# A change to a kernel

A Trainium2 kernel in Tile for eight cores. Each change is traced through the code before it is run; then its result is given, and at the end why.

## The inputs

From the reference program:

~~~python
D_MODEL = 1024
BATCH = 1
SEQ = 1024
DEPTH = 1
D_MIX = D_MODEL
D_CONV = D_MIX // 2
CONV_GROUPS = 8
CONV_WIDTH = 31
D_HGRN = D_MIX - D_CONV
HGRN_HEADS = 4
HGRN_HEAD_DIM = D_HGRN // HGRN_HEADS
HGRN_CHUNK = 64
D_IN = 2 * D_CONV + 4 * D_HGRN
PEER_HEADS = 8
PEER_KEY_DIM = 256
PEER_N_KEYS = 128
PEER_N_EXPERTS = PEER_N_KEYS * PEER_N_KEYS
PEER_TOPK = 16
PEER_BLOCK = 128
EPS = 1e-6
kernel_name = "hybrid_conv_hgrn2_peer_block"
_drawn_inputs = setup_float32
def setup_float32(seed: int = 0) -> dict:
    key = jax.random.key(0)
    ks = jax.random.split(key, 16)
    f32 = jnp.float32
    nrm = lambda k, shp, sc: jax.random.normal(k, shp, f32) * sc
    return {
        "x": jax.random.normal(ks[0], (BATCH, SEQ, D_MODEL), f32),
        "norm_mix_g": 1.0 + nrm(ks[1], (DEPTH, D_MODEL), 0.02),
        "w_in": nrm(ks[2], (DEPTH, D_MODEL, D_IN), D_MODEL ** -0.5),
        "conv_w": nrm(ks[3], (DEPTH, CONV_WIDTH, D_CONV), CONV_WIDTH ** -0.5),
        "conv_b": nrm(ks[4], (DEPTH, D_CONV), 0.02),
        "conv_norm_g": 1.0 + nrm(ks[5], (DEPTH, D_CONV), 0.02),
        "conv_norm_b": nrm(ks[6], (DEPTH, D_CONV), 0.02),
        "hgrn_lb_logits": nrm(ks[7], (DEPTH + 1, D_HGRN), 0.1),
        "hgrn_norm_g": 1.0 + nrm(ks[8], (DEPTH, D_HGRN), 0.02),
        "w_out": nrm(ks[9], (DEPTH, D_MIX, D_MODEL), D_MIX ** -0.5),
        "norm_ffn_g": 1.0 + nrm(ks[10], (DEPTH, D_MODEL), 0.02),
        "peer_w_query": nrm(ks[11], (DEPTH, D_MODEL, PEER_HEADS * PEER_KEY_DIM), D_MODEL ** -0.5),
        "peer_sub_keys": nrm(ks[12], (DEPTH, PEER_HEADS, 2, PEER_N_KEYS, PEER_KEY_DIM // 2),
                             (PEER_KEY_DIM // 2) ** -0.5),
        "peer_u": nrm(ks[13], (DEPTH, PEER_N_EXPERTS, D_MODEL), D_MODEL ** -0.5),
        "peer_v": nrm(ks[14], (DEPTH, PEER_N_EXPERTS, D_MODEL), 0.5),
        "final_norm_g": 1.0 + nrm(ks[15], (D_MODEL,), 0.02),
    }
def setup_float32(seed=0):
    import zlib
    import numpy as np
    out = dict(_drawn_inputs(seed))
    spreads = {}
    factors = {}
    for name, (base, spread) in spreads.items():
        noise = np.random.default_rng([zlib.crc32(name.encode()), seed]).standard_normal(out[name].shape)
        drawn = base * np.exp(spread * noise) if base else spread * noise
        out[name] = __import__('jax').numpy.asarray(drawn.astype(out[name].dtype))
    for name, factor in factors.items():
        out[name] = (out[name] * factor).astype(out[name].dtype)
    return out
def setup_inputs():
    return {k: jnp.asarray(v).astype(jnp.bfloat16) for k, v in setup_float32(0).items()}
~~~

## The kernel

This version passes the check below.

~~~python
import numpy as np
import ml_dtypes
from concourse import bass, mybir
F32 = mybir.dt.float32
BF = mybir.dt.bfloat16
I32 = mybir.dt.int32
AF = mybir.ActivationFunctionType
OP = mybir.AluOpType
AX = mybir.AxisListType
GROUPS = [list(range(8))]
EPS = 1e-6
DBG = {}
def input_shard_spec():
    pair = ("core_a", "core_b")
    every = ("core_a", "core_b", "hbm")
    return {
        "conv_w": (None, None, pair),
        "conv_b": (None, pair),
        "conv_norm_g": (None, pair),
        "conv_norm_b": (None, pair),
        "hgrn_lb_logits": (None, pair),
        "hgrn_norm_g": (None, pair),
        "peer_w_query": (None, None, every),
        "peer_sub_keys": (None, every, None, None, None),
        "peer_u": (None, every, None),
        "peer_v": (None, every, None),
    }
def _consts():
    bf = ml_dtypes.bfloat16
    ident = np.eye(128, dtype=np.float32)
    blk = np.kron(np.eye(2, dtype=np.float32), np.ones((64, 64), np.float32) / 64.0)
    cen = ident - blk
    iota = np.broadcast_to(np.arange(128, dtype=np.float32), (128, 128))
    ones128 = np.full((128, 128), 1.0 / 128, np.float32)
    sel = np.zeros((128, 64), np.float32)
    for r in range(8):
        for a in range(16):
            sel[r * 16 + a, a] = 1.0
            sel[r * 16 + a, 32 + 16 + a] = 1.0
    odd = np.broadcast_to((np.arange(8) % 2).astype(np.float32), (128, 8))
    cb = np.concatenate([ident, blk, cen, iota, ones128, sel, odd], axis=1).astype(bf)
    s = np.arange(128)[:, None]
    t = np.arange(512)[None, :] % 128
    tri = ((s // 64) == (t // 64)) & (s <= t)
    scan = np.broadcast_to((np.arange(512) % 64 != 0).astype(np.float32), (128, 512))
    iota4 = np.broadcast_to(np.arange(128).astype(np.int32), (128, 128))
    return cb, tri.astype(np.uint8), np.ascontiguousarray(scan).astype(bf), np.ascontiguousarray(iota4)
def kernel(tc, ins, outs):
    nc = tc.nc
    x = ins["x"][0]
    out = outs[0][0]
    cb_np, tri_np, scan_np, iota4_np = _consts()
    from contextlib import ExitStack
    es = ExitStack()
    per = es.enter_context(tc.sbuf_pool(name="per", bufs=1))
    xyp = es.enter_context(tc.sbuf_pool(name="xyp", bufs=1))
    m1cm = tc.sbuf_pool(name="m1", bufs=1)
    m1 = m1cm.__enter__()
    ps = es.enter_context(tc.psum_pool(name="ps1", bufs=1))
    def dbg(name, ap, shape, dt):
        if name in DBG:
            d = nc.dram_tensor(name, shape, dt)
            nc.sync.dma_start(out=d[:], in_=ap)
    def bank(shape=None, dt=F32):
        return ps.tile(shape or [128, 512], dt, name="bank", tag="bank", bufs=6)
    nc.scalar.preload_act_table_set("natural_log_exp_and_others")
    epsc = per.tile([128, 2], F32, name="epsc")
    nc.vector.memset(epsc[:, 0:1], EPS)
    nc.vector.memset(epsc[:, 1:2], -0.5)
    def rsqrt(o, i, scale=1.0):
        nc.scalar.activation(o, i, AF.Ln, bias=epsc[: o.shape[0]], scale=scale)
        nc.scalar.activation(o, o, AF.Exp, scale=-0.5)
    pid = nc.sync.partition_id()
    par = pid & 1
    grp64 = pid & 6
    pidv = nc.vector.partition_id()
    cb = per.tile([128, cb_np.shape[1]], BF, name="cb")
    nc.sync.dma_start(out=cb[:], in_=nc.inline_tensor(cb_np, "cbt")[:])
    ident, blk, cen = cb[:, 0:128], cb[:, 128:256], cb[:, 256:384]
    iota, on128, sel = cb[:, 384:512], cb[:, 512:640], cb[:, 640:704]
    flag = per.tile([128, 1], F32, name="flag")
    nc.vector.tensor_copy(flag[:], cb[:, bass.ds(pidv + 704, 1)])
    def stage(name, slot):
        return xyp.tile([128, 1024], BF, name=f"{name}{slot}", offset=2048 * slot)
    xh = [stage("xh", j) for j in range(5)]
    prm = m1.tile([8, 128], BF, name="prm")
    nc.vector.memset(prm[:], 0.0)
    cwr = m1.tile([48, 128], BF, name="cwr")
    nc.vector.memset(cwr[:], 0.0)
    scanm = m1.tile([128, 512], BF, name="scanm")
    trim = m1.tile([128, 512], mybir.dt.uint8, name="trim")
    win = m1.tile([128, 8, 6, 128], BF, name="win")
    wi = ins["w_in"][0].rearrange("(k p) (b q) -> p k b q", p=128, q=512)
    def load_x(j):
        nc.sync.dma_start(out=xh[j][:], in_=x[bass.ds(par * 512 + j * 128, 128), :])
    def load_win(b):
        nc.sync.dma_start(out=win[:, :, b, :], in_=wi[:, :, b, bass.ds(grp64 * 64, 128)])
    def load_prm(r0, nm):
        n = ins[nm].shape[0]
        nc.sync.dma_start(out=prm[r0 : r0 + n, :], in_=ins[nm][:])
    load_x(0)
    grow = m1.tile([1, 1024], BF, name="grow")
    nc.sync.dma_start(out=grow[:], in_=ins["norm_mix_g"][0:1, :])
    nc.sync.dma_start(out=cwr[0:31, :], in_=ins["conv_w"][0])
    nc.sync.dma_start(out=cwr[32:40, :], in_=ins["norm_mix_g"][0].rearrange("(k p) -> k p", p=128))
    nc.sync.dma_start(out=cwr[40:48, :], in_=ins["norm_ffn_g"][0].rearrange("(k p) -> k p", p=128))
    for j in range(1, 4):
        load_x(j)
    load_win(3)
    load_prm(0, "hgrn_lb_logits")
    nc.sync.dma_start(out=xh[4][0:32, :], in_=x[bass.ds(par * 480, 32), :])
    load_win(1)
    load_prm(2, "conv_norm_g")
    load_prm(3, "conv_norm_b")
    load_prm(4, "hgrn_norm_g")
    load_prm(5, "conv_b")
    load_win(0)
    nc.sync.dma_start(out=scanm[:], in_=nc.inline_tensor(scan_np, "scant")[:])
    load_win(2)
    load_win(4)
    nc.sync.dma_start(out=trim[:], in_=nc.inline_tensor(tri_np, "trit")[:])
    load_win(5)
    uts = [per.tile([128, 2, 1024], BF, name="us", tag="wqg", bufs=8) for _ in range(8)]
    wout = m1.tile([128, 8, 1024], BF, name="wout")
    wod = ins["w_out"][0].rearrange("(k p) d -> p k d", p=128)
    xown = m1.tile([128, 1024], BF, name="xown")
    skr = m1.tile([128, 2, 128], BF, name="skr")
    wq = per.tile([128, 8, 256], BF, name="wq")
    iota4 = per.tile([128, 128], I32, name="iota4")
    gfin = per.tile([128, 1024], BF, name="gfin")
    def load_u(i, after=None):
        if after is not None:
            nc.vector.tensor_copy(uts[i][0:1, 0, 0:1], after)
        nc.sync.dma_start(out=uts[i][:], in_=ins["peer_u"][0, i * 256 : i * 256 + 256, :].rearrange("(a p) d -> p a d", a=2))
    def load_wout(i, after=None):
        if after is not None:
            nc.vector.tensor_copy(wout[0:1, 2 * i, 0:1], after)
        nc.sync.dma_start(out=wout[:, 2 * i : 2 * i + 2], in_=wod[:, 2 * i : 2 * i + 2])
    def loads(step, after):
        if step == 0:
            for i in (3, 2, 1, 0):
                load_wout(i)
            nc.sync.dma_start(out=xown[0:64, :], in_=x[bass.ds(pid * 64, 64), :])
            nc.sync.dma_start(out=xown[64:128, :], in_=x[bass.ds(pid * 64 + 512, 64), :])
            load_u(0)
        if step == 1:
            for i in (1, 2, 3):
                load_u(i, after)
            nc.sync.dma_start(out=skr[:], in_=ins["peer_sub_keys"][0, 0].rearrange("p n d -> n p d"))
        if step == 2:
            for i in (4, 5):
                load_u(i, after)
        if step == 3:
            for i in (6, 7):
                load_u(i, after)
            nc.vector.tensor_copy(wq[0:1, 0, 0:1], after)
            nc.sync.dma_start(out=wq[:], in_=ins["peer_w_query"][0].rearrange("(k p) c -> p k c", p=128))
            nc.vector.tensor_copy(iota4[0:1, 0:1], after)
            nc.sync.dma_start(out=iota4[:], in_=nc.inline_tensor(iota4_np, "iota4t")[:])
    loads(0, None)
    uT = per.tile([128, 16, 8, 128], BF, name="uT")
    skT = per.tile([128, 2, 128], BF, name="skT")
    W = 544
    xT = m1.tile([128, 8, W], BF, name="xT")
    xr = m1.tile([128, 8], F32, name="xr")
    def x2(name):
        return m1.tile([128, 1024], BF, name=name, tag="x2", bufs=5)
    cwc = m1.tile([128, 31], F32, name="cwc")
    gm = per.tile([128, 16], F32, name="gm")
    cwd = m1.tile([128, 31, 128], BF, name="cwd")
    def proj(b, p=None, c0=0, c1=512):
        p = p or bank()
        for k in range(8):
            nc.tensor.matmul(p[:, c0:c1], lhsT=win[:, k, b, :], rhs=xT[:, k, 32 + c0 : 32 + c1], start=(k == 0), stop=(k == 7))
        return p
    def t(name, dt=F32, shape=(128, 512)):
        if shape[1] == W or len(shape) == 3:
            return m1.tile(list(shape), dt, name=name)
        if dt == F32:
            return m1.tile([128, 512], F32, name=name, tag="tf", bufs=13)
        return m1.tile([128, 512], BF, name=name, tag="tb", bufs=7)
    def sigmoid_(dst):
        nc.scalar.activation(dst, dst, AF.Exp, scale=-1.0)
        nc.scalar.activation(dst, dst, AF.Ln, bias=1.0)
        nc.scalar.activation(dst, dst, AF.Exp, scale=-1.0)
    LO = -41.0
    tiles = {}
    gmb = []
    def x_stat(j):
        n = 128 if j < 4 else 32
        xs = x2("xs")
        r = xr[0:n, j : j + 1]
        nc.scalar.activation(xs[0:n], xh[j][0:n, :], AF.Square, accum_out=r)
        if j < 4:
            c = 1.0 if j >= 2 else 2.0**-14
            nc.gpsimd.tensor_scalar(r, r, c / 1024, c * EPS, OP.mult, OP.add)
            nc.gpsimd.tensor_tensor(r, r, epsc[0:n, 1:2], OP.pow)
        else:
            nc.scalar.activation(r, r, AF.Ln, bias=epsc[0:n, 0:1], scale=1.0 / 1024)
            nc.scalar.activation(r, r, AF.Exp, scale=-0.5)
        tiles[j] = (n, xs, r)
    def x_norm(j):
        n, xs, r = tiles[j]
        if j < 2:
            for i in range(2):
                cs = slice(i * 512, i * 512 + 512)
                nc.vector.scalar_tensor_tensor(xs[:, cs], xh[j][:, cs], r, gmb[i][:], OP.mult, OP.mult)
        else:
            nc.vector.tensor_scalar(xs[0:n], xh[j][0:n, :], r, None, OP.mult)
        tp = bank([128, 8, 128], BF)
        for k in range(8):
            nc.tensor.transpose(tp[:, k, 0:n], xs[0:n, k * 128 : (k + 1) * 128], ident[0:n, 0:n])
        tiles[j] = (n, tp)
    def x_evac(j):
        n, tp = tiles[j]
        c0 = 32 + j * 128 if j < 4 else 0
        if j < 2:
            nc.scalar.copy(xT[:, :, c0 : c0 + n], tp[:, :, 0:n])
        else:
            nc.vector.tensor_tensor(xT[:, :, c0 : c0 + n], tp[:, :, 0:n], gm[:, 0:8].unsqueeze(2).to_broadcast([128, 8, n]), OP.mult)
    V_, A_ = nc.vector.tensor_copy, nc.scalar.copy
    held = []
    def u_transposes(es_, how, tag="ub"):
        for e, copy in zip(es_, how):
            tp = ps.tile([128, 8, 128], BF, name=tag, tag=tag, bufs=2 if tag == "ub" else 6)
            for k in range(8):
                nc.tensor.transpose(tp[:, k, :], uts[e // 2][:, e % 2, k * 128 : (k + 1) * 128], ident)
            if copy is None:
                held.append((uT[:, e], tp))
            else:
                copy(uT[:, e], tp[:])
    def u_evac(copy):
        dst, tp = held.pop(0)
        copy(dst, tp[:])
    srecv = m1.tile([128, 8, 128], BF, name="srecv")
    ysc = m1.tile([128, 8, 64], BF, name="ysc")
    ysh = m1.tile([128, 8, 64], BF, name="ysh")
    yrc = m1.tile([128, 8, 64], BF, name="yrc")
    yrh = m1.tile([128, 8, 64], BF, name="yrh")
    E_ = mybir.EngineType
    man = tc.manual_schedule(engines={E_.PE, E_.DVE, E_.Activation})
    man.__enter__()
    wu = ps.tile([128, 512], F32, name="ub", tag="ub", bufs=2)
    def warm(n):
        for _ in range(n):
            nc.tensor.matmul(wu[:], lhsT=ident, rhs=cb[:, 0:512], start=True, stop=True)
    for j in range(4):
        x_stat(j)
    warm(2)
    for i in range(2):
        gmb.append(bank())
        nc.tensor.matmul(gmb[i][:], lhsT=on128[0:1, :], rhs=grow[:, i * 512 : i * 512 + 512], start=True, stop=True)
    pp = bank([128, 48], BF)
    nc.tensor.transpose(pp[:], cwr[:], ident[0:48, 0:48])
    nc.vector.tensor_copy(gm[:], pp[:, 32:48])
    warm(5)
    x_norm(0)
    warm(3)
    x_norm(1)
    x_evac(0)
    x_evac(1)
    x_norm(2)
    x_norm(3)
    nc.vector.tensor_copy(cwc[:], pp[:, 0:31])
    for i in range(31):
        nc.gpsimd.tensor_scalar(cwd[:, i, :], cen, cwc[:, i : i + 1], 1.0, OP.mult, OP.mult)
    pf = bank()
    proj(3, pf, 0, 128)
    proj(3, pf, 128, 256)
    x_evac(2)
    x_stat(4)
    ppc = bank([128, 8], BF)
    nc.tensor.transpose(ppc[:], prm[:], ident[0:8, 0:8])
    pgt = bank()
    proj(1, pgt, 0, 128)
    proj(3, pf, 256, 384)
    x_evac(3)
    proj(3, pf, 384, 512)
    proj(1, pgt, 128, 512)
    pc = per.tile([128, 8], F32, name="pc")
    nc.vector.tensor_copy(pc[:], ppc[:])
    cng, cnb, hng = pc[:, 2:3], pc[:, 3:4], pc[:, 4:5]
    sc = m1.tile([128, 8], F32, name="sc")
    lb, oml, cbc = sc[:, 0:1], sc[:, 1:2], sc[:, 4:5]
    nc.vector.tensor_sub(sc[:, 5:6], pc[:, 1:2], pc[:, 0:1])
    cbb = m1.tile([128, 1], BF, name="cbb")
    nc.vector.tensor_copy(cbb[:], pc[:, 5:6])
    nc.scalar.activation(sc[:, 6:7], sc[:, 5:6], AF.Exp)
    zf = t("zf")
    nc.vector.tensor_scalar(zf[:], pf[:], LO, None, OP.max)
    nc.vector.tensor_scalar(sc[:, 6:7], sc[:, 6:7], 1e18, 1e-30, OP.min, OP.max)
    nc.vector.tensor_scalar(sc[:, 7:8], sc[:, 6:7], 1.0, None, OP.add)
    nc.vector.reciprocal(lb, sc[:, 7:8])
    nc.vector.tensor_mul(oml, lb, sc[:, 6:7])
    ef = t("ef")
    nc.scalar.activation(ef[:], zf[:], AF.Exp, scale=-1.0)
    l1 = t("l1")
    nc.scalar.activation(l1[:], ef[:], AF.Ln, bias=1.0)
    lf = t("lf")
    nc.scalar.activation(lf[:], ef[:], AF.Ln, bias=1.0, scale=lb)
    nc.scalar.activation(sc[:, 3:4], oml, AF.Ln)
    one8 = m1.tile([128, 8], F32, name="one8")
    nc.vector.memset(one8[:], 1.0)
    P = t("P", BF)
    nc.gpsimd.memset(P[:], 0.0)
    x_norm(4)
    pa = proj(0)
    et = t("et", F32, (128, W))
    nc.vector.tensor_scalar(et[:, 32:W], pgt[:], LO, None, OP.max)
    x_evac(4)
    zl = t("zl")
    nc.vector.tensor_add(zl[:], zf[:], l1[:])
    nc.vector.tensor_sub(lf[:], lf[:], l1[:])
    bc = t("bc")
    nc.vector.tensor_tensor_scan(bc[:], scanm[:], lf[:], 0.0, OP.mult, OP.add)
    sigmoid_(et[:, 32:W])
    ph = bank([128, 3, 32])
    for b in range(2):
        for k in range(8):
            nc.tensor.matmul(ph[:, b, :], lhsT=win[:, k, b, :], rhs=xT[:, k, 0:32], start=(k == 0), stop=(k == 7))
    nc.tensor.matmul(ph[:, 2, 0:1], lhsT=cen, rhs=cbb[:], start=True, stop=True)
    pv = proj(4)
    pq = proj(2)
    nc.vector.tensor_scalar(et[:, 0:32], ph[:, 1, :], LO, None, OP.max)
    sigmoid_(et[:, 0:32])
    vT = t("vT", BF)
    nc.scalar.copy(vT[:], pv[:])
    b3 = bc[:].rearrange("p (n t) -> p n t", t=64)
    d = t("d")
    nc.vector.tensor_tensor(d[:].rearrange("p (n t) -> p n t", t=64), b3, b3[:, :, 31:32].to_broadcast([128, 8, 64]), OP.subtract)
    nc.vector.tensor_scalar(d[:], d[:], -80.0, 80.0, OP.max, OP.min)
    nc.vector.tensor_add(zl[:], zl[:], d[:])
    Kt = t("Kt", BF)
    nc.scalar.activation(Kt[:], zl[:], AF.Exp, scale=-1.0, bias=sc[:, 3:4])
    hc = t("hc", BF, (128, W))
    nc.vector.tensor_mul(hc[:, 32:W], pa[:], et[:, 32:W])
    nc.vector.scalar_tensor_tensor(hc[:, 0:32], ph[:, 0, :], flag[:], et[:, 0:32], OP.mult, OP.mult)
    nc.vector.tensor_copy(cbc, ph[:, 2, 0:1])
    sm = m1.tile([128, 8, 8], F32, name="sm")
    blast, bmid = b3[:, :, 63], b3[:, :, 31]
    a_, m_, md_, cs_, am_, tmp_, rho = (sm[:, i, :] for i in range(7))
    nc.vector.tensor_sub(tmp_, blast, bmid)
    vp = bank([128, 4, 128], BF)
    for j in range(4):
        nc.tensor.transpose(vp[:, j, :], vT[:, j * 128 : (j + 1) * 128], ident)
    V = t("V", BF, (128, 4, 128))
    nc.scalar.copy(V[:], vp[:])
    nc.scalar.activation(m_, tmp_, AF.Exp)
    nc.scalar.activation(a_, blast, AF.Exp)
    nc.scalar.activation(md_, bmid, AF.Exp)
    kp = bank([128, 4, 128], BF)
    for j in range(4):
        nc.tensor.transpose(kp[:, j, :], Kt[:, j * 128 : (j + 1) * 128], ident)
    KT = t("KT", BF, (128, 4, 128))
    nc.vector.tensor_copy(KT[:], kp[:])
    nc.vector.tensor_mul(rho[:, 1:8], md_[:, 1:8], m_[:, 0:7])
    eq = t("eq")
    nc.vector.tensor_scalar(eq[:], pq[:], LO, None, OP.max)
    nc.scalar.activation(eq[:], eq[:], AF.Exp, scale=-1.0)
    nc.scalar.activation(eq[:], eq[:], AF.Ln, bias=1.0)
    cps = [None, None]
    def conv(h, j0, j1):
        for j in range(j0, j1):
            nc.tensor.matmul(cps[h][:], lhsT=cwd[:, j, :], rhs=hc[:, 2 + j + 256 * h : 258 + j + 256 * h], start=(j == 0), stop=(j == 30))
    sqc, rc, ec = t("sqc", BF), t("rc"), t("ec")
    halves = [slice(0, 256), slice(256, 512)]
    def conv_stat(h):
        cs = halves[h]
        nc.scalar.activation(sqc[:, cs], cps[h][:], AF.Square, bias=cbc)
    def conv_norm(h):
        cs = halves[h]
        vc = bank([128, 256])
        nc.tensor.matmul(vc[:], lhsT=blk, rhs=sqc[:, cs], start=True, stop=True)
        nc.scalar.activation(rc[:, cs], vc[:], AF.Ln, bias=epsc[:, 0:1])
        nc.scalar.activation(rc[:, cs], rc[:, cs], AF.Exp, scale=-0.5)
    def conv_norm2(h):
        cs = halves[h]
        nc.vector.scalar_tensor_tensor(rc[:, cs], cps[h][:], cbc, rc[:, cs], OP.add, OP.mult)
        nc.vector.tensor_scalar(rc[:, cs], rc[:, cs], cng, cnb, OP.mult, OP.add)
        nc.vector.tensor_scalar(ec[:, cs], rc[:, cs], LO, None, OP.max)
    def conv_out(h):
        nc.vector.tensor_mul(ysc[:, 4 * h : 4 * h + 4].rearrange("p s i -> p (s i)"), rc[:, halves[h]], ec[:, halves[h]])
    cps[0] = bank([128, 256])
    conv(0, 0, 5)
    ce, co = bank([128, 4, 128]), bank([128, 4, 128])
    for j in range(4):
        nc.tensor.matmul(ce[:, j, :], lhsT=KT[0:64, j, :], rhs=V[0:64, j, :], start=True, stop=True)
        nc.tensor.matmul(co[:, j, :], lhsT=KT[64:128, j, :], rhs=V[64:128, j, :], start=True, stop=True)
    S = m1.tile([128, 8, 128], F32, name="S")
    nc.vector.tensor_copy(S[:, 0, :], ce[:, 0, :])
    for n in range(1, 8):
        nc.vector.scalar_tensor_tensor(S[:, n, :], S[:, n - 1, :], rho[:, n : n + 1], (co if n % 2 else ce)[:, n // 2, :], OP.mult, OP.add)
    ssend = m1.tile([128, 128], BF, name="ssend")
    nc.vector.tensor_scalar(ssend[:], S[:, 7, :], m_[:, 7:8], None, OP.mult)
    cc1 = tc.collective(replica_groups=GROUPS, shared_outs=[srecv[:], yrc[:], yrh[:]], sems=3)
    cc = cc1.__enter__()
    inc = cc.remote_dma_broadcast_einops(srecv[:], ssend[:], remote_sem=cc.sems[0], repeat="R p f -> S p R f")
    cc.wait_inc(cc.sems[0], inc, acquire=[srecv[:]])
    Sb = m1.tile([128, 7, 128], BF, name="Sb")
    nc.gpsimd.tensor_tensor(Sb[:], S[:, 0:7, :], rho[:, 1:8].unsqueeze(2).to_broadcast([128, 7, 128]), OP.mult)
    nc.vector.tensor_sub(eq[:], d[:], eq[:])
    nc.scalar.activation(eq[:], eq[:], AF.Exp)
    loads(1, ssend[0:1, 0:1])
    nc.vector.memset(cs_[:, 0:1], 1.0)
    nc.vector.tensor_tensor_scan(cs_[:, 1:8], a_[:, 0:7], one8[:, 0:7], 1.0, OP.mult, OP.mult)
    nc.vector.scalar_tensor_tensor(am_, cs_, flag[:], md_, OP.mult, OP.mult)
    Qt = t("Qt", BF)
    nc.vector.tensor_mul(Qt[:], pq[:], eq[:])
    pg = proj(5)
    conv(0, 5, 27)
    sg = t("sg")
    nc.vector.tensor_scalar(sg[:], pg[:], LO, None, OP.max)
    sigmoid_(sg[:])
    scp = bank([128, 4, 128])
    for j in range(4):
        sl = slice(j * 128, (j + 1) * 128)
        nc.tensor.matmul(scp[:, j, :], lhsT=Kt[:, sl], rhs=Qt[:, sl], start=True, stop=True)
    conv(0, 27, 31)
    nc.vector.copy_predicated(P[:], trim[:], scp[:].rearrange("p j s -> p (j s)"))
    Qx = t("Qx", BF)
    nc.vector.tensor_tensor(
        Qx[:].rearrange("p (n t) -> p n t", t=64), Qt[:].rearrange("p (n t) -> p n t", t=64),
        am_.unsqueeze(2).to_broadcast([128, 8, 64]), OP.mult)
    conv_stat(0)
    op_ = bank()
    cps[1] = bank([128, 256])
    conv(1, 0, 4)
    for j in range(4):
        sl = slice(j * 128, (j + 1) * 128)
        nc.tensor.matmul(op_[:, sl], lhsT=V[:, j, :], rhs=P[:, sl], start=(j == 0), stop=False, skip_group_check=True)
    for n in range(1, 8):
        sl = slice(n * 64, (n + 1) * 64)
        nc.tensor.matmul(op_[:, sl], lhsT=Sb[:, n - 1, :], rhs=Qt[:, sl], start=False, stop=False, skip_group_check=True)
    og = t("og")
    nc.vector.scalar_tensor_tensor(og[:], pg[:], hng, sg[:], OP.mult, OP.mult)
    conv_norm(0)
    conv(1, 4, 6)
    sin = m1.tile([128, 128], BF, name="sin")
    nc.vector.tensor_copy(sin[:], srecv[:, bass.ds(pidv & 6, 1), :].rearrange("p a f -> p (a f)"))
    nc.tensor.matmul(op_[:], lhsT=sin[:], rhs=Qx[:], start=False, stop=True, skip_group_check=True)
    so = t("so", BF)
    nc.scalar.activation(so[:], op_[:], AF.Square)
    conv(1, 6, 10)
    vo = ps.tile([128, 512], F32, name="ub", tag="ub", bufs=2)
    nc.tensor.matmul(vo[:], lhsT=on128, rhs=so[:], start=True, stop=True)
    nc.vector.tensor_mul(og[:], og[:], op_[:])
    conv_norm2(0)
    ro = t("ro")
    nc.scalar.activation(ro[:], vo[:], AF.Ln, bias=epsc[:, 0:1])
    nc.scalar.activation(ro[:], ro[:], AF.Exp, scale=-0.5)
    nc.vector.tensor_mul(ysh[:].rearrange("p s i -> p (s i)"), og[:], ro[:])
    inc = cc.remote_dma_broadcast_einops(yrh[:], ysh[:], remote_sem=cc.sems[1], rearrange="R p S f -> S p R f")
    cc.wait_inc(cc.sems[1], inc, acquire=[yrh[:]])
    loads(2, ysh[0:1, 0, 0:1])
    sigmoid_(ec[:, halves[0]])
    conv_out(0)
    conv(1, 10, 31)
    conv_stat(1)
    u_transposes([0], [None])
    conv_norm(1)
    conv_norm2(1)
    u_transposes([1], [None])
    sigmoid_(ec[:, halves[1]])
    u_evac(V_)
    conv_out(1)
    inc = cc.remote_dma_broadcast_einops(yrc[:], ysc[:], remote_sem=cc.sems[2], rearrange="R p S f -> S p R f")
    cc.wait_inc(cc.sems[2], inc, acquire=[yrc[:]])
    loads(3, ysc[0:1, 0, 0:1])
    cc1.__exit__(None, None, None)
    u_evac(A_)
    h1 = per.tile([128, 1024], F32, name="h1")
    st = per.tile([128, 16], F32, name="st")
    wps = [bank(), bank()]
    for ct, yv in ((1, yrh), (0, yrc)):
        if ct == 0:
            u_transposes([2, 3], [V_, A_], "ub")
            u_transposes([4, 5, 6], [V_, V_, A_], "bank")
        for hf in range(2):
            for g in range(4):
                nc.tensor.matmul(
                    wps[hf][:], lhsT=yv[:, 2 * g : 2 * g + 2, :].rearrange("p r i -> p (r i)"),
                    rhs=wout[:, ct * 4 + g, hf * 512 : hf * 512 + 512], start=(ct == 1 and g == 0), stop=(ct == 0 and g == 3))
    junk = x2("junk")
    xn2 = x2("xn2")
    u_transposes([7, 8], [None, None], "ub")
    for hf in range(2):
        cs = slice(hf * 512, hf * 512 + 512)
        nc.vector.tensor_add(h1[:, cs], wps[hf][:], xown[:, cs])
        nc.scalar.activation(junk[:, cs], h1[:, cs], AF.Square, accum_out=st[:, hf : hf + 1])
    nc.vector.tensor_scalar(st[:, 3:4], st[:, 0:1], 1.0 / 1024, EPS, OP.mult, OP.add)
    u_evac(V_)
    nc.scalar.activation(st[:, 2:3], st[:, 1:2], AF.Ln, bias=st[:, 3:4], scale=1.0 / 1024)
    nc.scalar.activation(st[:, 2:3], st[:, 2:3], AF.Exp, scale=-0.5)
    xn2T = per.tile([128, 4, 8, 32], BF, name="xn2T")
    xall = [xyp.tile([128, 8, 2, 8, 32], BF, name=f"xall{i}", offset=8192 * i) for i in range(2)]
    nc.scalar.mul(xn2[:, 512:1024], h1[:, 512:1024], st[:, 2:3])
    nc.vector.tensor_scalar(xn2[:, 0:512], h1[:, 0:512], st[:, 2:3], None, OP.mult)
    xps = []
    for hf in range(2):
        xps.append(bank([128, 4, 128], BF))
        for k in range(4):
            nc.tensor.transpose(xps[hf][:, k, :], xn2[:, (hf * 4 + k) * 128 : (hf * 4 + k + 1) * 128], ident)
    for i in range(4):
        for hf in range(2):
            nc.vector.tensor_tensor(
                xn2T[:, i, hf * 4 : hf * 4 + 4, :], xps[hf][:, :, i * 32 : i * 32 + 32],
                gm[:, 8 + 4 * hf : 12 + 4 * hf].unsqueeze(2).to_broadcast([128, 4, 32]), OP.mult)
    u_evac(A_)
    tp = bank([128, 2, 128], BF)
    for i in range(2):
        nc.tensor.transpose(tp[:, i, :], skr[:, i, :], ident)
    V_(skT[:], tp[:])
    u_transposes([9, 10, 11], [A_, V_, V_], "ub")
    man.__exit__(None, None, None)
    m1cm.__exit__(None, None, None)
    NS = 8
    cc2 = tc.collective(replica_groups=GROUPS, shared_outs=[xh_[:] for xh_ in xall], sems=3)
    cc = cc2.__enter__()
    for i, sl in enumerate([slice(0, 1), slice(1, 2), slice(0, 2)]):
        dst, src = (xall[0], xn2T[:, sl]) if i < 2 else (xall[1], xn2T[:, 2:4])
        inc = cc.remote_dma_broadcast_einops(
            dst[:, :, sl].rearrange("p r a k t -> p r (a k t)"), src.rearrange("p a k t -> p (a k t)"),
            remote_sem=cc.sems[i], repeat="R p f -> S p R f")
        cc.wait_inc(cc.sems[i], inc, acquire=[dst[:, :, sl]])
    cc2.__exit__(None, None, None)
    m2 = es.enter_context(tc.sbuf_pool(name="m2", bufs=1))
    wk = es.enter_context(tc.sbuf_pool(name="wk", bufs=2))
    oh = es.enter_context(tc.sbuf_pool(name="oh", bufs=8))
    v = m2.tile([128, 16, 1024], BF, name="v")
    nc.vector.tensor_copy(gfin[0:1, 0:1], xall[1][0:1, 0, 0, 0, 0:1])
    nc.sync.dma_start(out=gfin[:], in_=ins["final_norm_g"][:].partition_broadcast(128))
    for e in range(8):
        nc.vector.tensor_copy(v[0:1, 2 * e, 0:1], xall[1][0:1, 0, 0, 0, 0:1])
        nc.sync.dma_start(
            out=v[:, 2 * e : 2 * e + 2, :], in_=ins["peer_v"][0, e * 256 : e * 256 + 256, :].rearrange("(a p) d -> p a d", a=2))
    def k4(name, shape, dt):
        return wk.tile(shape, dt, name=name, tag="k4", bufs=3)
    def k2(name, shape, dt):
        return wk.tile(shape, dt, name=name, tag="k2", bufs=4)
    UB = 12
    trecv = m2.tile([128, 8, 3, 16], BF, name="trecv")
    grecv = [per.tile([128, 8, 16, 16], BF, name="grecv", tag="wqg", bufs=8) for s in range(NS)]
    act = m2.tile([128, 16, 8, 128], BF, name="act")
    gsl = [None]
    def weights(n, cc):
        s, b = n // 4, n % 4
        if b == 0:
            gsl[0] = k4("gs", [128, 128, 16], BF)
        gs = gsl[0]
        gp = ps.tile([128, 4, 128], F32, name="ub", tag="ub", bufs=2)
        for i in range(4):
            tt = s * 16 + b * 4 + i
            A = oh.tile([128, 128], BF, name="ohP" if i % 2 else "ohA")
            B = oh.tile([128, 128], BF, name="ohB")
            (nc.gpsimd if i % 2 else nc.vector).tensor_scalar(A[:], iota, trT[:, 0, tt : tt + 1], None, OP.is_equal)
            nc.vector.tensor_scalar(B[:], iota, trT[:, 1, tt : tt + 1], trT[:, 2, tt : tt + 1], OP.is_equal, OP.mult)
            nc.tensor.matmul(gp[:, i, :], lhsT=B[:], rhs=A[:], start=True, stop=True)
        nc.scalar.copy(gs[:, :, b * 4 : b * 4 + 4], gp[:].rearrange("p t c -> p c t"))
        if b == 3:
            inc = cc.remote_dma_broadcast_einops(
                grecv[s][:].rearrange("p r e t -> p r (e t)"), gs[:].rearrange("p (s e) t -> p s (e t)", s=8),
                remote_sem=cc.sems[1 + s], rearrange="R p S f -> S p R f")
            cc.wait_inc(cc.sems[1 + s], inc, acquire=[grecv[s][:]])
    def experts(e, hf):
        up = bank([128, 8, 2, 32])
        for k in range(8):
            nc.tensor.matmul(up[:], lhsT=uT[:, e, k, :], rhs=xall[hf][:, :, :, k, :], start=(k == 0), stop=(k == 7))
        nc.scalar.activation(act[:, e, :, hf * 64 : hf * 64 + 64], up[:].rearrange("p r a t -> p r (a t)"), AF.Gelu)
    def gated(s):
        H = wk.tile([128, 16, 128], BF, name="H", bufs=2)
        for e in range(0, 16, 4):
            nc.vector.tensor_tensor(
                H[:, e : e + 4, :].rearrange("p e (r t) -> p e r t", t=16), act[:, e : e + 4, :, s * 16 : s * 16 + 16],
                grecv[s][:, :, e : e + 4, :].rearrange("p r e t -> p e r t"), OP.mult)
        return H
    def combine(s, H, hf, ys):
        yp = bank()
        for e in range(16):
            nc.tensor.matmul(yp[:], lhsT=H[:, e, :], rhs=v[:, e, hf * 512 : hf * 512 + 512], start=(e == 0), stop=(e == 15))
        nc.scalar.copy(ys[:, hf * 512 : hf * 512 + 512], yp[:])
    def send(s, ys, cols, cc, sem):
        inc = cc.remote_dma_broadcast_einops(yr[s][:, cols], ys[:, cols], remote_sem=sem, rearrange="R (S a) d -> S (R a) d")
        cc.wait_inc(sem, inc, acquire=[yr[s][:, cols]])
    class Finish:
        def __init__(self, i, u, src, o0, o1):
            self.i, self.u, self.src, self.o0, self.o1 = i, u, src, o0, o1
            n = 16 if src == [2 * u] else 32
            self.rows = slice(32 * u, 32 * u + n)
            self.h = k4("hfin", [128, 1024], F32)
            self.fs = k2("fs", [128, 1024], BF)
        def half(self, hf):
            rows, h = self.rows, self.h
            n = rows.stop - rows.start
            cs = slice(hf * 512, hf * 512 + 512)
            fp = bank()
            for i, s in enumerate(self.src):
                nc.tensor.matmul(fp[rows, :], lhsT=sel[:, i * 32 : i * 32 + n], rhs=yr[s][:, cs], start=(i == 0), stop=(i == len(self.src) - 1))
            nc.vector.tensor_add(h[rows, cs], fp[rows, :], h1[rows, cs])
            c = 4 + hf
            nc.scalar.activation(self.fs[rows, cs], h[rows, cs], AF.Square, accum_out=st[rows, c : c + 1])
            if hf == 0:
                nc.vector.tensor_scalar(st[rows, 6:7], st[rows, 4:5], 1.0 / 1024, EPS, OP.mult, OP.add)
        def end(self, cc, sem):
            rows, h, fs, i = self.rows, self.h, self.fs, self.i
            nc.vector.tensor_mul(h[rows, 0:512], h[rows, 0:512], gfin[rows, 0:512])
            nc.scalar.activation(st[rows, 7:8], st[rows, 5:6], AF.Sqrt, bias=st[rows, 6:7], scale=1.0 / 1024)
            nc.vector.reciprocal(st[rows, 8:9], st[rows, 7:8])
            nc.scalar.mul(fs[rows, 0:512], h[rows, 0:512], st[rows, 8:9])
            nc.vector.scalar_tensor_tensor(fs[rows, 512:1024], h[rows, 512:1024], st[rows, 8:9], gfin[rows, 512:1024], OP.mult, OP.mult)
            o0, o1 = self.o0, self.o1
            inc = cc.remote_dma_broadcast_einops(fr[i][:].rearrange("r p f -> p r f"), fs[o0:o1], remote_sem=sem, repeat="R p f -> S p R f")
            cc.wait_inc(sem, inc, acquire=[fr[i][:]])
            nc.sync.dma_start(
                out=out.rearrange("(g r i) d -> g r i d", g=2, r=8)[o0 // 64, :, o0 % 64 : o0 % 64 + o1 - o0], in_=fr[i][:])
    cc2 = tc.collective(replica_groups=GROUPS, shared_outs=[trecv[:]] + [g[:] for g in grecv], sems=NS + 1)
    cc = cc2.__enter__()
    man = tc.manual_schedule(engines={mybir.EngineType.PE})
    man.__enter__()
    qT = k4("qT", [128, 2, 8, 128], BF)
    sall = [k4("sall", [128, 8, 128], I32) for _ in range(2)]
    def queries(q, hf, a=None):
        a = slice(0, 2) if a is None else slice(a, a + 1)
        n = 32 * (a.stop - a.start)
        qp = bank([128, 8, a.stop - a.start, 32])
        for k in range(8):
            nc.tensor.matmul(qp[:], lhsT=wq[:, k, q * 128 : q * 128 + 128], rhs=xall[hf][:, :, a, k, :], start=(k == 0), stop=(k == 7))
        t0 = hf * 64 + a.start * 32
        (nc.vector.tensor_copy if q else nc.scalar.copy)(qT[:, q, :, t0 : t0 + n], qp[:].rearrange("p r a t -> p r (a t)"))
    def scores(c):
        sp = bank([128, 4, 128])
        for i in range(4):
            nc.tensor.matmul(sp[:, i, :], lhsT=qT[:, i % 2, 2 * c + i // 2, :], rhs=skT[:, i % 2, :], start=True, stop=True)
        nc.vector.scalar_tensor_tensor(
            sall[c // 2][:, c % 2 * 4 : c % 2 * 4 + 4, :], sp[:].bitcast(I32), -128,
            iota4[:].unsqueeze(1).to_broadcast([128, 4, 128]), OP.bitwise_and, OP.bitwise_or)
    for a in range(2):
        for q in range(2):
            queries(q, 0, a)
    for q in range(2):
        queries(q, 1)
    experts(0, 0)
    for c in range(4):
        scores(c)
    top = m2.tile([128, 16, 16], F32, name="top")
    for hp in range(16):
        sv = sall[hp // 8][:, hp % 8, :].bitcast(F32)
        nc.vector.max(top[:, hp, 0:8], sv)
        mr = wk.tile([128, 128], F32, name="mr")
        nc.vector.match_replace(mr[:], top[:, hp, 0:8], sv, -3.0e38)
        nc.vector.max(top[:, hp, 8:16], mr[:])
    t4 = top[:].rearrange("p (h q) a -> p h q a", q=2)
    ti = top[:].bitcast(I32).rearrange("p (h q) a -> p h q a", q=2)
    c1 = m2.tile([128, 8, 16], I32, name="c1")
    c2 = m2.tile([128, 8, 16], I32, name="c2")
    nc.vector.tensor_scalar(c1[:], ti[:, :, 0, :], 127, 7, OP.bitwise_and, OP.logical_shift_left)
    nc.vector.tensor_scalar(c2[:], ti[:, :, 1, :], 127, None, OP.bitwise_and)
    mx = m2.tile([128, 8], F32, name="mx")
    nc.vector.tensor_add(mx[:], t4[:, :, 0, 0], t4[:, :, 1, 0])
    s1m = m2.tile([128, 8, 16], F32, name="s1m")
    nc.vector.scalar_tensor_tensor(s1m[:], t4[:, :, 0, :], -0.25, mx[:].unsqueeze(2).to_broadcast([128, 8, 16]), OP.add, OP.subtract)
    NC = 50
    cand = m2.tile([128, 8, NC], F32, name="cand")
    code = m2.tile([128, 8, NC], I32, name="code")
    o = 0
    for a0, na, nb in [(0, 1, 16), (1, 1, 8), (2, 1, 5), (3, 1, 4), (4, 1, 3), (5, 3, 2), (8, 8, 1)]:
        n = na * nb
        ov = lambda tl: tl[:, :, o : o + n].rearrange("p h (a b) -> p h a b", b=nb)
        A = lambda tl: tl[:, :, a0 : a0 + na].unsqueeze(3).to_broadcast([128, 8, na, nb])
        B = lambda tl: tl[:, :, 0:nb].unsqueeze(2).to_broadcast([128, 8, na, nb])
        nc.vector.tensor_tensor(ov(cand), A(s1m), B(t4[:, :, 1, :]), OP.add)
        nc.vector.tensor_tensor(ov(code), A(c1), B(c2), OP.bitwise_or)
        o += n
    assert o == NC
    cp_ = m2.tile([128, 8, NC], I32, name="cp_")
    nc.vector.scalar_tensor_tensor(
        cp_[:].rearrange("p a b -> p (a b)"), cand[:].rearrange("p a b -> p (a b)").bitcast(I32), -16384,
        code[:].rearrange("p a b -> p (a b)"), OP.bitwise_and, OP.bitwise_or)
    top2 = m2.tile([128, 8, 16], F32, name="top2")
    for h in range(8):
        sv = cp_[:, h, :].bitcast(F32)
        nc.vector.max(top2[:, h, 0:8], sv)
        mr = wk.tile([128, NC], F32, name="mr2")
        nc.vector.match_replace(mr[:], top2[:, h, 0:8], sv, -3.0e38)
        nc.vector.max(top2[:, h, 8:16], mr[:])
    ii = m2.tile([128, 2, 128], I32, name="ii")
    tf = top2[:].bitcast(I32).rearrange("p h k -> p (h k)")
    nc.vector.tensor_scalar(ii[:, 0, :], tf, 16383, 7, OP.bitwise_and, OP.logical_shift_right)
    nc.vector.tensor_scalar(ii[:, 1, :], tf, 127, None, OP.bitwise_and)
    ex = m2.tile([128, 8, 16], F32, name="ex")
    quarter = m2.tile([128, 1], F32, name="quarter")
    nc.vector.memset(quarter[:], 0.25)
    nc.scalar.activation(ex[:], top2[:], AF.Exp, bias=quarter[:])
    sm8 = m2.tile([128, 8], F32, name="sm8")
    nc.vector.tensor_reduce(sm8[:], ex[:], AX.X, OP.add)
    nc.vector.reciprocal(sm8[:], sm8[:])
    trio = m2.tile([128, 8, 3, 16], BF, name="trio")
    nc.vector.tensor_copy(trio[:, :, 0:2, :].rearrange("p r i k -> p i r k"), ii[:].rearrange("p i (r k) -> p i r k", k=16))
    nc.vector.tensor_tensor(trio[:, :, 2, :], ex[:], sm8[:].unsqueeze(2).to_broadcast([128, 8, 16]), OP.mult)
    inc = cc.remote_dma_broadcast_einops(
        trecv[:].rearrange("p r i k -> p r (i k)"), trio[:].rearrange("p r i k -> p r (i k)"), remote_sem=cc.sems[0], rearrange="R p S f -> S p R f")
    cc.wait_inc(cc.sems[0], inc, acquire=[trecv[:]])
    trc = m2.tile([128, 3, 8, 16], BF, name="trc")
    nc.vector.tensor_copy(trc[:], trecv[:].rearrange("p r i k -> p i r k"))
    for h in range(1, UB):
        experts(h // 2, h % 2)
        if h in (1, 3, 5, 7):
            u_transposes([12 + h // 2], [A_ if h in (1, 5) else V_], "ub")
    tp3 = bank([128, 3, 128], BF)
    for i in range(3):
        nc.tensor.transpose(tp3[:, i, :], trc[:, i].rearrange("p r k -> p (r k)"), ident)
    trT = m2.tile([128, 3, 128], F32, name="trT")
    nc.vector.tensor_copy(trT[:], tp3[:])
    b = 0
    for h in range(UB, 32):
        experts(h // 2, h % 2)
        while b < 32 and b < (h - UB) * 1.75:
            weights(b, cc)
            b += 1
    while b < 32:
        weights(b, cc)
        b += 1
    man.__exit__(None, None, None)
    cc2.__exit__(None, None, None)
    yr = [xyp.tile([128, 1024], BF, name=f"yr{s}", offset=2048 * s) for s in range(NS)]
    fr = [nc.dram_tensor(f"fr{u}", [8, 32 if u < 3 else 16, 1024], BF) for u in range(5)]
    cc2 = tc.collective(replica_groups=GROUPS, shared_outs=[y[:] for y in yr] + [f_[:] for f_ in fr], sems=NS + 6)
    cc = cc2.__enter__()
    fsem = cc.sems[NS + 1 :]
    full = slice(0, 1024)
    with tc.manual_schedule(engines={mybir.EngineType.PE}):
        H = gated(0)
        for s in range(NS - 1):
            Hn = gated(s + 1)
            ys = k2("ys", [128, 1024], BF)
            combine(s, H, 0, ys)
            combine(s, H, 1, ys)
            send(s, ys, full, cc, cc.sems[s])
            H = Hn
            if s >= 2 and s % 2 == 0:
                u = s // 2 - 1
                f = Finish(u, u, [s - 2, s - 1], 32 * u, 32 * u + 32)
                f.half(0)
                f.half(1)
                f.end(cc, fsem[u])
        s = NS - 1
        ys = k2("ys", [128, 1024], BF)
        combine(s, H, 0, ys)
        send(s, ys, slice(0, 512), cc, cc.sems[s])
        combine(s, H, 1, ys)
        send(s, ys, slice(512, 1024), cc, cc.sems[s + 1])
        f3 = Finish(3, 3, [6], 96, 112)
        f4 = Finish(4, 3, [6, 7], 112, 128)
        f3.half(0)
        f3.half(1)
        f4.half(0)
        f3.end(cc, fsem[3])
        f4.half(1)
        f4.end(cc, fsem[4])
    cc2.__exit__(None, None, None)
    es.close()
~~~

## The check

Each version is built for the chip and then run in the instruction-level simulator with its race detector on. The run must end, and the outputs must be finite and agree with the reference within bounds. A version can fail by a data race, a semaphore race, a deadlock, NaN or inf, wrong values, a read of memory that it has not written, or a refusal by the build. The simulator fills memory that was never written with NaN and refuses most reads of bytes that still belong to an earlier tile. Tile gives a tile its slot at its first write; tiles of one tag take their slots in the order in which the code first writes them, while other ready work may be reordered; a deadlock over slots is found when the kernel is built.

## Change 1, to the kernel above

~~~diff
--- before.py
+++ after.py
@@ -125,7 +125,7 @@
     wod = ins["w_out"][0].rearrange("(k p) d -> p k d", p=128)
     xown = m1.tile([128, 1024], BF, name="xown")
     skr = m1.tile([128, 2, 128], BF, name="skr")
-    wq = per.tile([128, 8, 256], BF, name="wq")
+    wq = per.tile([128, 8, 256], BF, name="wq", tag="H", bufs=2)
     iota4 = per.tile([128, 128], I32, name="iota4")
     gfin = per.tile([128, 1024], BF, name="gfin")
     def load_u(i, after=None):
@@ -534,7 +534,7 @@
         nc.sync.dma_start(
             out=v[:, 2 * e : 2 * e + 2, :], in_=ins["peer_v"][0, e * 256 : e * 256 + 256, :].rearrange("(a p) d -> p a d", a=2))
     def k4(name, shape, dt):
-        return wk.tile(shape, dt, name=name, tag="k4", bufs=3)
+        return wk.tile(shape, dt, name=name, tag="k4", bufs=4)
     def k2(name, shape, dt):
         return wk.tile(shape, dt, name=name, tag="k2", bufs=4)
     UB = 12
@@ -550,7 +550,7 @@
         gp = ps.tile([128, 4, 128], F32, name="ub", tag="ub", bufs=2)
         for i in range(4):
             tt = s * 16 + b * 4 + i
-            A = oh.tile([128, 128], BF, name="ohP" if i % 2 else "ohA")
+            A = oh.tile([128, 128], BF, name="ohP" if i % 2 else "ohA", bufs=10 if i % 2 else 8)
             B = oh.tile([128, 128], BF, name="ohB")
             (nc.gpsimd if i % 2 else nc.vector).tensor_scalar(A[:], iota, trT[:, 0, tt : tt + 1], None, OP.is_equal)
             nc.vector.tensor_scalar(B[:], iota, trT[:, 1, tt : tt + 1], trT[:, 2, tt : tt + 1], OP.is_equal, OP.mult)
@@ -567,17 +567,18 @@
             nc.tensor.matmul(up[:], lhsT=uT[:, e, k, :], rhs=xall[hf][:, :, :, k, :], start=(k == 0), stop=(k == 7))
         nc.scalar.activation(act[:, e, :, hf * 64 : hf * 64 + 64], up[:].rearrange("p r a t -> p r (a t)"), AF.Gelu)
     def gated(s):
-        H = wk.tile([128, 16, 128], BF, name="H", bufs=2)
+        H = per.tile([128, 16, 128], BF, name="H", tag="H", bufs=2)
         for e in range(0, 16, 4):
             nc.vector.tensor_tensor(
                 H[:, e : e + 4, :].rearrange("p e (r t) -> p e r t", t=16), act[:, e : e + 4, :, s * 16 : s * 16 + 16],
                 grecv[s][:, :, e : e + 4, :].rearrange("p r e t -> p e r t"), OP.mult)
         return H
-    def combine(s, H, hf, ys):
+    def combine(s, H, cs, ys):
         yp = bank()
+        n = cs.stop - cs.start
         for e in range(16):
-            nc.tensor.matmul(yp[:], lhsT=H[:, e, :], rhs=v[:, e, hf * 512 : hf * 512 + 512], start=(e == 0), stop=(e == 15))
-        nc.scalar.copy(ys[:, hf * 512 : hf * 512 + 512], yp[:])
+            nc.tensor.matmul(yp[:, 0:n], lhsT=H[:, e, :], rhs=v[:, e, cs], start=(e == 0), stop=(e == 15))
+        nc.scalar.copy(ys[:, cs], yp[:, 0:n])
     def send(s, ys, cols, cc, sem):
         inc = cc.remote_dma_broadcast_einops(yr[s][:, cols], ys[:, cols], remote_sem=sem, rearrange="R (S a) d -> S (R a) d")
         cc.wait_inc(sem, inc, acquire=[yr[s][:, cols]])
@@ -588,22 +589,24 @@
             self.rows = slice(32 * u, 32 * u + n)
             self.h = k4("hfin", [128, 1024], F32)
             self.fs = k2("fs", [128, 1024], BF)
-        def half(self, hf):
+        def part(self, cs):
             rows, h = self.rows, self.h
-            n = rows.stop - rows.start
-            cs = slice(hf * 512, hf * 512 + 512)
+            m, n = cs.stop - cs.start, rows.stop - rows.start
             fp = bank()
             for i, s in enumerate(self.src):
-                nc.tensor.matmul(fp[rows, :], lhsT=sel[:, i * 32 : i * 32 + n], rhs=yr[s][:, cs], start=(i == 0), stop=(i == len(self.src) - 1))
-            nc.vector.tensor_add(h[rows, cs], fp[rows, :], h1[rows, cs])
-            c = 4 + hf
-            nc.scalar.activation(self.fs[rows, cs], h[rows, cs], AF.Square, accum_out=st[rows, c : c + 1])
-            if hf == 0:
-                nc.vector.tensor_scalar(st[rows, 6:7], st[rows, 4:5], 1.0 / 1024, EPS, OP.mult, OP.add)
+                nc.tensor.matmul(fp[rows, 0:m], lhsT=sel[:, i * 32 : i * 32 + n], rhs=yr[s][:, cs], start=(i == 0), stop=(i == len(self.src) - 1))
+            nc.vector.tensor_add(h[rows, cs], fp[rows, 0:m], h1[rows, cs])
+            sq, acc = st[rows, 9:10], st[rows, 6:7]
+            nc.scalar.activation(self.fs[rows, cs], h[rows, cs], AF.Square, accum_out=sq)
+            if cs.start == 0:
+                nc.vector.tensor_scalar(acc, sq, 1.0 / 1024, EPS, OP.mult, OP.add)
+                nc.vector.tensor_mul(h[rows, cs], h[rows, cs], gfin[rows, cs])
+            elif cs.stop < 1024:
+                nc.vector.scalar_tensor_tensor(acc, sq, 1.0 / 1024, acc, OP.mult, OP.add)
+            else:
+                nc.scalar.activation(st[rows, 7:8], sq, AF.Sqrt, bias=acc, scale=1.0 / 1024)
         def end(self, cc, sem):
             rows, h, fs, i = self.rows, self.h, self.fs, self.i
-            nc.vector.tensor_mul(h[rows, 0:512], h[rows, 0:512], gfin[rows, 0:512])
-            nc.scalar.activation(st[rows, 7:8], st[rows, 5:6], AF.Sqrt, bias=st[rows, 6:7], scale=1.0 / 1024)
             nc.vector.reciprocal(st[rows, 8:9], st[rows, 7:8])
             nc.scalar.mul(fs[rows, 0:512], h[rows, 0:512], st[rows, 8:9])
             nc.vector.scalar_tensor_tensor(fs[rows, 512:1024], h[rows, 512:1024], st[rows, 8:9], gfin[rows, 512:1024], OP.mult, OP.mult)
@@ -723,38 +726,40 @@
     cc2.__exit__(None, None, None)
     yr = [xyp.tile([128, 1024], BF, name=f"yr{s}", offset=2048 * s) for s in range(NS)]
     fr = [nc.dram_tensor(f"fr{u}", [8, 32 if u < 3 else 16, 1024], BF) for u in range(5)]
-    cc2 = tc.collective(replica_groups=GROUPS, shared_outs=[y[:] for y in yr] + [f_[:] for f_ in fr], sems=NS + 6)
+    cc2 = tc.collective(replica_groups=GROUPS, shared_outs=[y[:] for y in yr] + [f_[:] for f_ in fr], sems=NS + 7)
     cc = cc2.__enter__()
-    fsem = cc.sems[NS + 1 :]
+    fsem = cc.sems[NS + 2 :]
     full = slice(0, 1024)
     with tc.manual_schedule(engines={mybir.EngineType.PE}):
         H = gated(0)
+        lo, hi = slice(0, 512), slice(512, 1024)
         for s in range(NS - 1):
             Hn = gated(s + 1)
             ys = k2("ys", [128, 1024], BF)
-            combine(s, H, 0, ys)
-            combine(s, H, 1, ys)
+            combine(s, H, lo, ys)
+            combine(s, H, hi, ys)
             send(s, ys, full, cc, cc.sems[s])
             H = Hn
             if s >= 2 and s % 2 == 0:
                 u = s // 2 - 1
                 f = Finish(u, u, [s - 2, s - 1], 32 * u, 32 * u + 32)
-                f.half(0)
-                f.half(1)
+                f.part(lo)
+                f.part(hi)
                 f.end(cc, fsem[u])
         s = NS - 1
         ys = k2("ys", [128, 1024], BF)
-        combine(s, H, 0, ys)
-        send(s, ys, slice(0, 512), cc, cc.sems[s])
-        combine(s, H, 1, ys)
-        send(s, ys, slice(512, 1024), cc, cc.sems[s + 1])
         f3 = Finish(3, 3, [6], 96, 112)
         f4 = Finish(4, 3, [6, 7], 112, 128)
-        f3.half(0)
-        f3.half(1)
-        f4.half(0)
-        f3.end(cc, fsem[3])
-        f4.half(1)
+        parts = [lo, slice(512, 768), slice(768, 1024)]
+        for i, cs in enumerate(parts):
+            combine(s, H, cs, ys)
+            send(s, ys, cs, cc, cc.sems[s + i])
+            if i == 0:
+                f3.part(lo)
+                f3.part(hi)
+                f3.end(cc, fsem[3])
+        for cs in parts:
+            f4.part(cs)
         f4.end(cc, fsem[4])
     cc2.__exit__(None, None, None)
     es.close()
~~~

### Trace

1. Hunks in order.
 - `wq` moves to tag `"H"`, `bufs=2`, in `per`.
 - `k4` goes from 3 to 4 slots in `wk`.
 - Tag `ohP` goes from 8 to 10 slots; `ohA` stays at 8.
 - `gated` takes `H` from `per`, tag `"H"`, instead of `wk`.
 - `combine` takes a column slice and writes `yp[:, 0:n]`.
 - `half` becomes `part`, with `st` columns 6, 7, 9; the `gfin` multiply and the Sqrt leave `end`.
 - Semaphores go from NS+6 to NS+7, and `fsem` starts at NS+2.
 - The last step runs three column parts, with `f3` between them.

2. Tag `"H"`: do the shapes agree? `wq` is 8·256·2 = 4096 bytes per partition and `H` is 16·128·2 = 4096. Slots by first write: `wq` 0, H(0) 1, H(1) 0, H(2) 1, and so on. H(1) needs `wq` released. Its last readers are the `queries` matmuls, which stand in PE order before `experts(0, 0)` and so long before any `gated`. H(2) is requested at s=1, after `combine(0, ...)` has been issued at s=0. No slot cycle is formed.

3. Space, since SBUF in this kernel is nearly full. The Trainium skill's SBUF page gives 224 KiB active less 16 KiB of descriptor scratch, about 208 KiB, which is 212992 bytes per partition. Small tiles are rounded to 32 bytes.

 `per` after the change: `epsc` 32, `cb` 712·2 = 1424 (1440), `flag` 32, `wqg` 8·4096 = 32768, `H` 2·4096 = 8192, `iota4` 512, `gfin` 2048, `uT` 32768, `skT` 512, `gm` 64, `pc` 32, `h1` 4096, `st` 64, `xn2T` 2048. Sum 84608. Before it was 80512.

 `xyp`: `xall` reaches 8192 + 8192 = 16384, and `yr` reaches the same.

4. The second half, with `m2`, `wk`, `oh` open.
 `m2`: `v` 32768, `act` 32768, `trecv`, `trio`, `trc` 3·768, `top` 1024, `c1`, `c2` 1024, `mx`, `quarter`, `sm8` 96, `s1m` 512, `cand`, `code`, `cp_` 4800, `top2` 512, `ii` 1024, `ex` 512, `trT` 1536. Sum 78880.
 `wk` before: `k4` 12288, `k2` 8192, `H` 8192, `mr` 1024, `mr2` 448; sum 30144. After: 30144 − 8192 + 4096 = 26048.
 `oh`: 6144 before, 6656 after.
 Before: 80512 + 16384 + 78880 + 30144 + 6144 = 212064. After: 84608 + 16384 + 78880 + 26048 + 6656 = 212576. That is 416 below 212992, so this half fits, and the extra `k4` slot is paid for by `wq` sharing with `H`.

5. Does the first half fit too? There `m1` is open on top of `per` and `xyp`, and `wk` does not exist yet, so removing `H` from `wk` saves nothing.
 `m1`: `prm` 256, `cwr` 256, `scanm` 1024, `trim` 512, `win` 12288, `grow` 2048, `wout` 16384, `xown` 2048, `skr` 512, `xT` 8·544·2 = 8704, `xr` 32, `x2` 5·2048 = 10240, `cwc` 128, `cwd` 31·128·2 = 7936, `tf` 13·2048 = 26624, `tb` 7·1024 = 7168, `srecv` 2048, `ysc`/`ysh`/`yrc`/`yrh` 4096, `sc`/`cbb`/`one8` 96, `et` 2176, `hc` 1088, `sm` 256, `V` and `KT` 2048, `S` 4096, `ssend` 256, `Sb` 1792, `sin` 256.
 Running: 2048 through `trim`, 14336, 16384, 32768, 34816, 35328, 44032, 44064, 54304, 54432, 62368, 88992, 96160, 98208, 102304, 102400, 104576, 105664, 105920, 107968, 112064, 112320, 114112, 114368.
 Before: 80512 + 16384 + 114368 = 211264, below 212992 by 1728. After: 84608 + 16384 + 114368 = 215360, above it by 2368.

6. Can the second `H` slot escape that sum? `per` is entered before `xyp` and `m1`, and `m1cm.__exit__` comes only after all the mixing code. `wq` is written inside that region, so the tag with its two slots belongs to `per` while `m1` is open. If pool space were taken slot by slot only at first write, the second slot (first written by H(0)) and `gfin` would come after `m1`; the live bytes would then be at most 215360 − 6144 = 209216, which fits. The printed lines do not show how the pool reserves. `per` below two further pools suggests a fixed extent that counts every slot.

7. `combine` and `part` operands. `yp[:, 0:256]` stays inside one 2 KiB bank, and `v[:, e, cs]` is in range. `fp[rows, 0:m]` keeps its start partitions at 32u, with `f3` on 96:112 and `f4` on 96:128. `st` has 16 columns, so column 9 exists; it is written by `accum_out=sq` before each read.

8. The statistics. For `[lo, hi]`: `acc` = sq/1024 + EPS, then Sqrt(sq/1024 + acc). For three parts the middle trip adds sq/1024 onto `acc`. The `elif` takes 512:768 and the `else` takes 768:1024, because `cs.stop` is 1024. The in-place `gfin` multiply of columns 0:512 follows the Square that reads them; Tile tracks that write after read. `end` scales 0:512 and multiplies 512:1024 by `gfin` once. The arithmetic is the same as before.

9. `f3` and `f4` share `st` rows 96:112. `f3.end` stands wholly before `f4.part(lo)`, and its reads of columns 7 and 8 are tracked against the later writes. `gfin` was loaded before the experts.

10. Semaphores: s=7 uses `cc.sems[7]`, `[8]`, `[9]`; `fsem` is 10 to 14, five entries, indices 0 to 4 used. 8 + 7 = 15 covers them, and each has one increment source.

11. Order at the end: `f3.part(lo)` on PE needs yr[6], sent at s=6 before anything of s=7. No send waits for a later one. Tag `k2` by first write: ys(7), `f3.fs`, `f4.fs`, with older tiles releasing after their sends; four slots suffice. `k4` with four holds `f3.h` and `f4.h` easily. The one-hot tiles take a constant `bufs` per name.

12. Weighing: the numerics, semaphores and slot order close. What stays open is the first half's space, 215360 against 212992, with the passing version at 211264 and 212064 in its two halves, both just under the same limit. If `per` reserves both `H` slots from the start, the build refuses the kernel for lack of space, and it does so before any simulation. Only slot-by-slot reservation would let it through. The refusal is the likelier forecast.

Verdict before the run: the build refuses it (chance of passing: 40 in 100).

### Result

The version was refused by the build.

~~~text
ValueError: Not enough space for pool "m1" with 111.6875 kb per partition, max_allocated=0 in MemoryType.SB. There was 109.21875 kb per partition left
Pool allocated at kernel.py:58
~~~

## Trying a fix

Steps 5 and 6 found this: "m1" needs 111.6875 kb (114368 bytes) and 109.21875 kb (111840) is left, 2528 bytes short. The repair must keep the second `H` slot out of `per` while `m1` is open; placing it in `wk` preserves the sharing with `wq`.

~~~diff
--- before.py
+++ after.py
@@ -126,5 +126,5 @@
     xown = m1.tile([128, 1024], BF, name="xown")
     skr = m1.tile([128, 2, 128], BF, name="skr")
-    wq = per.tile([128, 8, 256], BF, name="wq", tag="H", bufs=2)
+    wq = per.tile([128, 8, 256], BF, name="wq", tag="H", bufs=1)
     iota4 = per.tile([128, 128], I32, name="iota4")
     gfin = per.tile([128, 1024], BF, name="gfin")
@@ -568,5 +568,5 @@
         nc.scalar.activation(act[:, e, :, hf * 64 : hf * 64 + 64], up[:].rearrange("p r a t -> p r (a t)"), AF.Gelu)
     def gated(s):
-        H = per.tile([128, 16, 128], BF, name="H", tag="H", bufs=2)
+        H = (per if s % 2 else wk).tile([128, 16, 128], BF, name="H", tag="H", bufs=1)
         for e in range(0, 16, 4):
             nc.vector.tensor_tensor(
~~~

`per` falls by 4096 bytes, so 115936 is left against the 114368 of `m1`. Later `m2` 78880, `wk` 30144 and `oh` 6656 make 115680, only 256 below 115936. H(0) takes the `wk` slot and H(1) the released `wq` slot, and each later `H` reuses the slot of two steps before, as with two rotating slots. The thin second-half margin and the still unrun ending of three parts are the remaining risks. Chance of passing: 88 in 100.

The patched version passed the check.

The pass confirms that both halves fit and that the split tags schedule; the patched version was not run on a chip. The patch cures the fault and keeps `wq` sharing bytes with the odd `H` tiles, giving up only one common tag. "The repair must keep the second `H` slot out of `per`" is too strong: moving `gfin` and `iota4` to `m2` would free 2560 bytes, untested, with a later `iota4` load.

## Why change 1 failed

A pool asks for its full extent when it is allocated. Every slot of every tag without `offset=` counts, even one first written after a later pool has closed. The result's message shows this: the space left for `m1` was already reduced by a slot that nothing had written yet. The starting kernel was protected because its `H` slots lay in `wk`, entered only after `m1cm.__exit__`, and `wq` took one slot in `per`.

On a chip. The build refuses this version, so no program exists and nothing reaches a chip.

The trace in hindsight. Step 5 decided it; its `m1` total is exact. Its "above it by 2368" and "below 212992 by 1728" are slightly off: by the message the figures are 2528 and 1568. The 160 bytes between them are not explained by any printed line, and the Trainium skill's SBUF page gives only about 208 KiB.

Step 6 left the reservation open and leaned towards "a fixed extent that counts every slot"; the result settles that, since slot-by-slot reservation would have fitted. Step 4's half fits: the patched version moves 4096 bytes from `per` to `wk`, so its total of 212576 is unchanged. The margin "416 below 212992" becomes 256 once the same 160 bytes are taken off. The slot order of step 2 survives as two tags of one slot each, used in turn. Step 8's "The arithmetic is the same as before" holds up to rounding: the sum of squares of `f4` is now grouped in three parts instead of two, and the patched version still agrees with the reference within bounds.

To carry over. When a tile or a slot is added to a pool that stays open over several phases, add up every phase's open pools with all slots counted: space freed in a later pool does not help an earlier phase.
